# A change to a kernel

A Trainium2 kernel in raw Bass. Each change is traced through the code before it is run; then its result is given, and at the end why.

## The inputs

From the reference program:

~~~python
D_MODEL = 1024
BATCH = 1
SEQ = 512
DEPTH = 2
HEAD_DIM = 64
N_Q_HEADS = 8
N_KV_HEADS = 2
GQA_GROUP = N_Q_HEADS // N_KV_HEADS
WINDOW = 128
ROPE_THETA = 10000.0
RET_HEADS = 4
RET_QK_DIM = 128
RET_V_DIM = 2 * RET_QK_DIM
RET_CHUNK = 128
RET_THETA = 10000.0
D_FF = 4 * D_MODEL
EPS = 1e-6
ATT_Q = N_Q_HEADS * HEAD_DIM
ATT_KV = N_KV_HEADS * HEAD_DIM
RET_QK = RET_HEADS * RET_QK_DIM
RET_V = RET_HEADS * RET_V_DIM
SPLIT_SIZES = (ATT_Q, ATT_KV, ATT_KV, RET_QK, RET_QK, RET_V, RET_V, D_MODEL, D_MODEL)
W_IN = sum(SPLIT_SIZES)
SPLIT_POINTS = tuple(int(v) for v in np.cumsum(SPLIT_SIZES)[:-1])
GRID_W = 64
CTX_LEN = 256
D_MIX = D_MODEL
D_MLSTM = D_MIX // 2
D_NA = D_MIX - D_MLSTM
H_MLSTM = D_MLSTM // HEAD_DIM
H_NA = D_NA // HEAD_DIM
N_GATE = 4 * H_MLSTM
D_IN = 4 * D_MLSTM + 3 * D_NA + N_GATE
MLSTM_CHUNK = 64
NA_ROWS_MAX = 8
NA_COLS = 16
D_FF_2 = 4 * D_MODEL
N_MOD = 6
ROPE_BASE = 10000.0
F_BIAS_LO = 3.0
F_BIAS_HI = 6.0
_drawn_inputs = setup_inputs
def setup_inputs(seed=0):
    out = dict(first_inputs(seed))
    for name, value in second_inputs(seed + 1).items():
        if name != "x":
            out[name + "_2"] = value
    return out
def setup_inputs(seed=0):
    import zlib
    import numpy as np
    out = dict(_drawn_inputs(seed))
    spreads = {}
    factors = {'sinks': 6.938,
     'norm1_g_2': 5.777,
     'mlstm_norm_g_2': 8.0,
     'rpb_2': 8.0,
     'norm2_g_2': 4.381,
     'final_g_2': 2.844}
    for name, (base, spread) in spreads.items():
        noise = np.random.default_rng([zlib.crc32(name.encode()), seed]).standard_normal(out[name].shape)
        drawn = base * np.exp(spread * noise) if base else spread * noise
        out[name] = jnp.asarray(drawn.astype(out[name].dtype))
    for name, factor in factors.items():
        out[name] = (out[name] * factor).astype(out[name].dtype)
    return out
~~~

## The kernel

This version passes the check below. Parts that the changes do not touch are left out, as marked.

~~~python
P = 128
D_MODEL, SEQ, DEPTH = 1024, 512, 2
KT = D_MODEL // P
HALF_KT = KT // 2
TT = SEQ // P
D_FF = 4 * D_MODEL
QUARTERS = D_FF // D_MODEL
EPS = 1e-6
HEAD = 64
WINDOW = 128
ATT_HEADS, ATT_GROUPS = 8, 2
ATT_Q, ATT_KV = 512, 128
RET_HEADS, RET_QK, RET_V = 4, 128, 256
CTX = 256
ALL = CTX + SEQ
# ... lines 16 to 21 left out
RING, RAW = 4, 2
# ... lines 23 to 26 left out
SEVENS = (0,)
BLOCK_FF, HALF_BLOCKS = 4, D_FF // 512 - 2
# ... lines 29 to 75 left out
    at = np.cumsum([0, ATT_Q, ATT_KV, ATT_KV, RET_HEADS * RET_QK, RET_HEADS * RET_QK,
                    RET_HEADS * RET_V, RET_HEADS * RET_V, D_MODEL])
# ... lines 78 to 105 left out
        first = {"q": 0, "k": 512, "v": 1024, "o": 1536, "nq": 2048, "nk": 2560, "nv": 3072}
# ... lines 107 to 149 left out
def hybrid_then_dit(nc, dram, out):
# ... lines 151 to 153 left out
    F, R = mybir.dt.float32, mybir.dt.float32r
# ... lines 155 to 158 left out
    def sb(name, at, shape, dt=F):
# ... lines 160 to 187 left out
    DYN = 135 * KB
# ... lines 189 to 292 left out
    t_hi = sb("t_hi", DYN, [2, 7, ALL // 2], R)
    t_lo = sb("t_lo", DYN + 21 * KB, [2, 7, ALL // 2], R)
    t_sum = sb("t_sum", DYN + 42 * KB, [3, ALL // 2])
    hid = sb("hid", DYN + 54 * KB, [2 * ALL])
# ... lines 297 to 308 left out
    with ctx:
# ... lines 310 to 318 left out
        hi_ready, lo_ready, chunk_used = sem("hi_ready"), sem("lo_ready"), sem("chunk_used")
        bank_read = [sem(f"bank_read{j}") for j in range(RING)]
# ... lines 321 to 339 left out
        v2_ready, uhi_ready, ulo_ready = sem("v2_ready"), sem("uhi_ready"), sem("ulo_ready")
# ... lines 341 to 352 left out
        token_sums, tokens_hi, tokens_lo = sem("token_sums"), sem("tokens_hi"), sem("tokens_lo")
        seventh_ready, seventh_read = sem("seventh_ready"), sem("seventh_read")
# ... lines 355 to 374 left out
        X, C = slice(CTX, ALL), slice(0, CTX)
        FIRST_MOD = 2 * DEPTH
# ... lines 377 to 385 left out
        RB_X, RB_C = 5, 6
# ... lines 387 to 414 left out
        def sevens_before(L):
            return sum(l in SEVENS for l in range(L))
        def tiles_before(L):
            return DEPTH * N_MLP + sum(KT if l in SEVENS else N_MLP for l in range(L))
        def squares_before(L):
            return (DEPTH + L) * N_MLP
        def wide_half(need_ctx):
            return (ALL if need_ctx else SEQ) // 2
        def pair_of(L, b, m):
            return b * BLOCK_FF + (sevens_before(L) * HALF_BLOCKS * BLOCK_FF + m)
        def sums_of(L, b, e):
# ... lines 426 to 432 stand in the diff
            return [(hp, c, t) for hp in range(H2 // 2) for c, n in ((0, TT), (1, CT if need_ctx else 0)) for t in range(n)]
        def x_units(u, units):
            return sum(1 for hp, c, t in units[:u] if not c)
        def place(u, need_ctx):
            return (2 if need_ctx else 3) * u + 1
        def tiles_after(u, units, need_ctx, late, late_last):
            end = [4 * c + 3 + (late if c + 1 < N_TILES else late_last) for c in range(N_TILES)]
# ... lines 440 to 489 left out
        def _(pool):
            def lower(g, j):
                pool.wait_ge(hi_ready, g * RING + (j + 1))
                for a in range(0, KT * P, LOWER):
                    c = slice(a, a + LOWER)
                    last = nc.gpsimd.tensor_tensor(w_lo[:, j, c], w_raw[:, j % RAW, c], w_hi[:, j, c].bitcast(F), ALU.subtract)
# ... lines 496 to 594 left out
        def _(pe):
# ... lines 596 to 603 left out
            def arrive(g, j, more=0):
                pe.wait_ge(lo_ready, g * RING + (j + 1 + more))
                pe.wait_ge(bank_read[j], g + 2)
            def first_chunk(g, j, n):
# ... lines 608 to 614 left out
                last.then_inc(chunk_used, 1)
# ... lines 616 to 622 left out
            def chunk(g, j, rhs_hi, rhs_lo, pads=0):
                arrive(g, j, pads)
                product(g, j, ps[:, j, :], rhs_hi, rhs_lo).then_inc(chunk_used, 1 + pads)
# ... lines 626 to 650 left out
            with pe.Fori(0, DEPTH) as l:
# ... lines 652 to 697 left out
                half(0, 1).then_inc(chunk_used, 1)
                pe.wait_ge(v_done, l + 1)
                for u in range(N_ATT):
# ... lines 701 to 718 left out
                    if c < N_ATT:
                        half(j, 1).then_inc(chunk_used, 1)
# ... lines 721 to 771 left out
                half(0, 1).then_inc(chunk_used, 1)
# ... lines 773 to 782 left out
                for j in range(RING):
# ... lines 784 to 786 left out
                    product(g0 + G_WA, j, ps[:, 4 + j, :], o_hi, o_lo, range(4, 8)).then_inc(chunk_used, 1)
# ... lines 788 to 792 left out
                with pe.Fori(0, 2) as i:
                    for j in range(RING):
# ... lines 795 to 802 left out
                        last.then_inc(chunk_used, 1)
# ... lines 804 to 811 left out
                def down(q):
                    with pe.Fori(0, 2) as i:
                        for j in range(RING):
# ... lines 815 to 821 left out
                            last.then_inc(chunk_used, 1)
# ... lines 823 to 843 left out
            def sums_2(n, need_ctx):
                second = tokens_of(parts_of(need_ctx)[1])
                for one in range(2):
# ... lines 847 to 850 left out
                    for t in second:
                        last = nc.tensor.matmul(ps[:, 7, t:t + 1], squares_2[one * (KT - 1)][:, t * P:(t + 1) * P], ones[:, 0:1],
                                                start=(one == 0 and t == second[0]), stop=(one == 1), skip_group_check=True)
                last.then_inc(sq_used, 1)
            def spread_2(n, need_ctx):
                second = tokens_of(parts_of(need_ctx)[1])
                pe.wait_ge(diag_ready, n + 1)
                nc.tensor.matmul(ps[:, AHEAD_2[n - FIRST_MOD - 1], 0:len(second) * P], ones, diag_2[:, second[0]:ST, :].rearrange("p t q -> p (t q)"),
# ... lines 859 to 899 left out
            def normed(g, j, need_ctx):
                arrive(g, j)
                for k in range(KT):
                    last = blocks_2(j, k, c_hi[:, k, :], c_lo[:, k, :], need_ctx)
                last.then_inc(chunk_used, 1)
            def first_normed(g, need_ctx, n):
                first, second = parts_of(need_ctx)
                def first_block(j, k):
                    if k == 0:
                        arrive(g, j)
                    block_2(ps[:, 4 + j, 0:CTX] if need_ctx else ps[:, j, 0:CTX], j, k, c_hi[:, k, :], c_lo[:, k, :], first)
                ahead_ramp(n, need_ctx, [(j, k) for j in range(RING - 1) for k in range(KT)], first_block)
                for k in range(KT):
                    pe.wait_ge(hlo_ready, tiles_at(n, second) + k + 1)
                    for j in range(RING - 1):
                        last = block_2(ps[:, j, :] if need_ctx else ps[:, j, CTX:SEQ], j, k, c_hi[:, k, :], c_lo[:, k, :], second)
                        if k == KT - 1:
                            last.then_inc(chunk_used, 1)
                normed(g, RING - 1, need_ctx)
            def hidden_chunk(g, j, done, need_ctx):
                arrive(g, j)
                for k in range(KT):
                    pe.wait_ge(ulo_ready, done + (k + 1))
                    last = blocks_2(j, k, u2_hi[:, k, :], u2_lo[:, k, :], need_ctx)
                last.then_inc(chunk_used, 1)
            def hidden_down(g, q, L, need_ctx):
# ... lines 926 to 936 stand in the diff
                    nc.tensor.matmul(ps[:, bank, 0:wide], hi[:, w], t_l, start=False, stop=False, skip_group_check=True)
# ... lines 938 to 977 stand in the diff
                    up_after_sevens(L, b, g + b * 2, need_ctx)
                    down_by_sevens(L, b, g + b * 2, need_ctx)
                up_after_sevens(L, HALF_BLOCKS, g + 2 * HALF_BLOCKS, need_ctx)
                for j in range(RING):
                    normed(g + 2 * HALF_BLOCKS + 1, j, need_ctx)
            def hidden_last(g, L, n, need_ctx):
                first, second = parts_of(need_ctx)
                done = tiles_before(L) + (0 if L in SEVENS else (QUARTERS - 1) * KT)
                for j in range(RING):
                    hidden_chunk(g, j, done, need_ctx)
                for j in range(RING - 2):
                    hidden_chunk(g + 1, j, done, need_ctx)
                for j in range(RING - 2, RING):
                    arrive(g + 1, j)
# ... lines 992 to 994 left out
                for j in range(RING - 2, RING):
                    for k in range(KT):
                        last = block_2(ps[:, j, 0:second.stop - second.start], j, k, u2_hi[:, k, :], u2_lo[:, k, :], second)
# ... lines 998 to 1003 left out
                    last.then_inc(chunk_used, 1)
# ... lines 1005 to 1010 left out
            def attention(L, need_ctx, first, g0):
                def blocks(p):
                    return 2 * KT if has_ctx(p, need_ctx) and (L, p) != (1, 2) else KT
                def parts(p, a):
                    g, j, end = g0 + p // RING, p % RING, blocks(p)
                    if a >= end:
                        return
                    if a == 0:
                        pe.wait_ge(lo_ready, g * RING + j + 1)
                        if p >= 2:
                            pe.wait_ge(bank_read[(p - 2) % RING], g0 + (p - 2) // RING + 3)
                    if a == KT and p >= 1:
                        pe.wait_ge(bank_read[(p - 1) % RING], g0 + (p - 1) // RING + 3)
                    for i in range(a, a + 4):
                        last = one_block(p, i)
                    if a + 4 == end:
                        last.then_inc(chunk_used, 1)
# ... lines 1028 to 1034 left out
                def finish(p):
                    if p in BY_TOKEN:
                        src = zm[:, Z_TILES.index(p) % 2, :] if STREAM_2[p][0] == "v" else zn[:, :]
                        to_tokens(src, L * len(BY_TOKEN) + BY_TOKEN.index(p), p % 2, 2)
                def roped(*tiles):
                    pe.wait_ge(rope_2, L * len(ROTATED) + max(ROTATED.index(AT[one]) for one in tiles) + 1)
# ... lines 1041 to 1057 left out
                for k in range(KT):
                    pe.wait_ge(hlo_ready, tiles_at(FIRST_MOD + 2 * L, X) + k + 1)
                    for p in range(2):
                        last = one_block(p, k)
                        if k == KT - 1:
                            last.then_inc(chunk_used, 1)
                for p in range(2, FILLS[0][0]):
                    for q in range(blocks(p) // 4):
                        parts(p, 4 * q)
# ... lines 1067 to 1074 left out
                for v in range(SLOTS):
# ... lines 1076 to 1078 left out
                    second = max(1, n // 2 - 1)
                    third = min(n - 1, second + max(1, n // 4))
# ... lines 1081 to 1104 left out
            def neighborhood(L, need_ctx, g0, parts, finish):
# ... lines 1106 to 1194 left out
                for i, u in enumerate(rest):
                    if u + 1 < len(units):
                        scores(u + 1)
                    if i:
                        share = early[(i - 1) * len(early) // (len(rest) - 1):i * len(early) // (len(rest) - 1)]
                        for c, k, part in share:
# ... lines 1201 to 1205 left out
                            if (c, k, part) == early[0]:
                                last.then_inc(chunk_used, 3)
# ... lines 1208 to 1221 left out
                for c in range(2):
                    for part in both:
                        last = out_block(c, KT - 1, part)
                    last.then_inc(chunk_used, 1)
                for c in range(2, KT - 2):
# ... lines 1227 to 1236 left out
                    last.then_inc(chunk_used, 1)
# ... lines 1238 to 1244 left out
                for c in range(KT - 2, KT):
# ... lines 1246 to 1254 left out
                    last.then_inc(chunk_used, 1)
# ... lines 1256 to 1297 left out
            def mlstm_results(L, v, first):
# ... lines 1299 to 1304 left out
                fresh = [True, True]
# ... lines 1306 to 1363 left out
        def _(act):
# ... lines 1365 to 1574 left out
            def ahead_tail(n, need_ctx, L, col, done):
                first, second = parts_of(need_ctx)
# ... lines 1577 to 1618 left out
            def normed(n, second, L, col):
                for k in range(KT):
                    act.wait_ge(hf_ready, tiles_at(n, X) - FIRST_H * KT + (k + 1))
                    at = L * ADA + col + k
                    nc.scalar.activation(c_hi[:, k, second], hf_2[:, k % 2, second], ACT.Identity, bias=mod[:, 0, at:at + 1]).then_inc(hhi_ready, 1)
# ... lines 1624 to 1651 left out
            def gate_columns(L):
# ... lines 1653 to 1656 left out
                nc.scalar.activation(wkey_t[:, :, :, :], weight[:, :, 0:2, 0:H2], ACT.Copy).then_inc(key_copied, 1)
            def attention(L, need_ctx, first, g0):
                heads = (ST - first) * 2
                def take(p, then_split=True):
# ... lines 1661 to 1663 left out
                    act.wait_ge(chunk_used, g * RING + (j + 1))
                    if kind in ("q", "k", "v", "nv"):
                        z = Z_TILES.index(p)
                        if z >= 2:
                            before = Z_TILES[z - 2]
                            if before in ROTATED:
                                act.wait_ge(rope_2, L * len(ROTATED) + ROTATED.index(before) + 1)
                            else:
                                act.wait_ge(bank_read[before % RING], g0 + before // RING + 3)
                    if kind in ("q", "k"):
                        if has_ctx(p, need_ctx):
                            nc.scalar.activation((qm if kind == "q" else km)[:, hp, C], c_bank, ACT.Copy)
                        nc.scalar.activation(zm[:, z % 2, X], x_bank, ACT.Copy).then_inc(bank_read[j], 1)
                    elif kind == "v":
                        nc.scalar.activation(zm[:, z % 2, C], c_bank, ACT.Copy)
                        nc.scalar.activation(zm[:, z % 2, X], x_bank, ACT.Copy).then_inc(z_ready, 1)
                    elif kind == "nv":
# ... lines 1681 to 1684 left out
                        nc.scalar.activation(zn[:, X].rearrange("p (c r) -> p c r", r=GRID_ROWS),
                                             x_bank.rearrange("p (r c) -> p c r", c=GRID_W), ACT.Copy).then_inc(z_ready, 1)
# ... lines 1687 to 1690 left out
                    elif kind in ("nq", "nk"):
# ... lines 1692 to 1699 left out
                        nc.scalar.activation(one, bank, ACT.Copy).then_inc(bank_read[j], 1)
# ... lines 1701 to 1717 left out
                def keys_by_token(hp):
# ... lines 1719 to 1721 left out
                    nc.scalar.activation(k_tok[:, :, :].rearrange("p t d -> p (t d)"), ps[:, 3:5, :].rearrange("p b t -> p (b t)")[:, 0:ALL],
                                         ACT.Copy, scale=HEAD ** -0.5).then_inc(ktok_copied, 1)
                def squares_of(hp):
                    act.wait_ge(ln_p, (L * PAIRS + hp) * 2 + 1)
                    nc.scalar.activation(hq[:, first:ST, :, :], hs[:, hp % 2, first:ST, :, :], ACT.Square).then_inc(ln_a, 1)
# ... lines 1727 to 1729 left out
                def upper(hp):
                    act.wait_ge(yu_ready, L * 4 + (hp + 1))
                    nc.scalar.activation(ym_hi[:, hp, first * P:ALL], qm[:, hp, first * P:ALL], ACT.Copy).then_inc(yhi_ready, 1)
# ... lines 1733 to 1791 left out
                def context_scores(u):
# ... lines 1793 to 1798 left out
                    nc.scalar.activation(sn[:, u % 2, :, NA_KEYS:NA_KEYS + CTX], ps[:, 3:5, NA_KEYS:NA_KEYS + CTX], ACT.Copy,
                                         scale=HEAD ** -0.5).then_inc(nsc_done, 1)
                def by_key(u):
# ... lines 1802 to 1805 left out
                    nc.scalar.activation(pn[:, :, 0:wide], ps[:, 5:7, 0:wide], ACT.Copy).then_inc(pt_copied, 1)
                def output_upper(u):
                    hp, c, t = units[u]
                    act.wait_ge(pv_ready, unit0 + (u + 1))
                    if c:
                        nc.scalar.activation(yn_hi[hp][:, C], ps[:, 7, 0:CTX], ACT.Copy).then_inc(ohi_ready, 1)
                        return
                    nc.scalar.activation(by_row(yn_hi[hp][:, X]), by_column(ps[:, 7, :]), ACT.Copy).then_inc(ohi_ready, 1)
# ... lines 1814 to 1848 left out
            for L in range(DEPTH):
# ... lines 1850 to 1855 left out
                normed(FIRST_MOD + 2 * L, X, L, 0)
# ... lines 1857 to 1861 left out
                normed(FIRST_MOD + 2 * L + 1, parts_of(need_ctx)[1], L, 3 * KT)
                lo = first * P
                def up_2(q):
                    with act.Fori(0, 2) as i:
                        g = g0 + q * 4 + i + G_UP
                        for j in range(RING):
                            act.wait_ge(chunk_used, g * RING + (j + 1))
# ... lines 1869 to 1872 left out
                            act.wait_ge(v2_ready, q * KT + i * 4 + (squares_before(L) + j + 1))
                            nc.scalar.activation(u2_hi[:, ds(i * 4 + j, 1), lo:ALL].rearrange("p o t -> p (o t)"), hf_2[:, j % 2, lo:ALL], ACT.Copy).then_inc(uhi_ready, 1)
                def split_parts(g, j, pair):
                    act.wait_ge(chunk_used, g * RING + (j + 1))
                    act.wait_ge(part_sums, pair * 4 + 4)
                    nc.scalar.activation(s_hi[j][:, :], s_raw[:, :], ACT.Copy).then_inc(parts_hi, 1)
                    nc.scalar.activation(w_hi[:, j, :], w_raw[:, j % RAW, :], ACT.Copy).then_inc(hi_ready, 1)
# ... lines 1880 to 1905 stand in the diff
                    positive(g, 0)
                    split(g, 0)
                    block_of_sevens(L, 0, g)
                    with act.Fori(1, HALF_BLOCKS) as b:
                        block_of_sevens(L, b, g + b * 2)
                    last, two, before = g + 2 * HALF_BLOCKS, 2 * wide_half(need_ctx), (QUARTERS - 1) * KT
                    for i in range(KT):
                        at, j = last + i // RING, i % RING
                        if i:
                            if i >= 2:
                                act.wait_ge(ulo_ready, tiles_before(L) + i - 1)
                            positive(at, j)
                            split(at, j)
                        act.wait_ge(v2_ready, squares_before(L) + before + i + 1)
                        nc.scalar.activation(u2_hi[:, i, lo:ALL], hid[:, i % 2 * two:(i % 2 + 1) * two], ACT.Copy).then_inc(uhi_ready, 1)
# ... lines 1921 to 1929 left out
                done = g0 + G_UP + 4 * QUARTERS - 2
                for k in range(KT - 2):
                    split(done + k // RING, k % RING)
                    square_2(k, 0 if need_ctx else CT, done)
                ahead_tail(FIRST_MOD + 2 * L + 2, need_ctx, L + 1, 0, done)
        @block.vector
        def _(dve):
# ... lines 1937 to 1948 left out
            def lower(n, k, gain):
                dve.wait_ge(hhi_ready, n * KT + (k + 1))
                nc.vector.scalar_tensor_tensor(h_lo[:, k, :], x[:, k, :], gain[:, k:k + 1], h_hi[:, k, :].bitcast(F),
                                               ALU.mult, ALU.subtract).then_inc(hlo_ready, 1)
# ... lines 1953 to 1971 left out
            with dve.Fori(0, DEPTH) as l:
# ... lines 1973 to 1985 left out
                def rope(n, g, j, cos, sin, dst):
                    dve.wait_ge(bank_read[j], g + 3)
                    if not isinstance(n, int) or n:
# ... lines 1989 to 2015 left out
                def output_lower(u):
# ... lines 2017 to 2020 left out
                    nc.vector.tensor_tensor(o_lo[at], ps[rows, 7, 0:2 * P].rearrange("p (e q) -> p e q", e=2),
                                            o_hi[at].bitcast(F), ALU.subtract).then_inc(olo_ready, 1)
# ... lines 2023 to 2102 left out
                with dve.Fori(0, 2) as i:
                    g = g0 + i + G_RG
                    def ret_lower(j):
                        dve.wait_ge(rhi_ready, l * KT + i * 4 + (j + 1))
                        one = (slice(None), ds(i * 4 + j, 1), slice(None))
                        nc.vector.tensor_tensor(r_lo[one].rearrange("p o t -> p (o t)"), tmp_2[:, j % 2, :],
                                                r_hi[one].rearrange("p o t -> p (o t)").bitcast(F), ALU.subtract).then_inc(rlo_ready, 1)
                    for j in range(RING):
                        dve.wait_ge(chunk_used, g * RING + (j + 1))
# ... lines 2112 to 2126 left out
                with dve.Fori(0, 2) as i:
                    for m in range(RING):
                        (ga, ja), (gb, jb), (gy, jy) = [(g0 + i * 3 + (G_MIX + c // RING), c % RING) for c in range(3 * m, 3 * m + 3)]
                        one = (slice(None), ds(i * 4 + m, 1), slice(None))
                        for g, j, dst in ((ga, ja, stage), (gb, jb, stage_2)):
                            dve.wait_ge(chunk_used, g * RING + (j + 1))
# ... lines 2133 to 2137 left out
                        dve.wait_ge(chunk_used, gy * RING + (jy + 1))
# ... lines 2139 to 2147 left out
                        nc.vector.tensor_tensor(mix_lo[one].rearrange("p o t -> p (o t)"), tmp_2[:, m % 2, :],
                                                mix_hi[one].rearrange("p o t -> p (o t)").bitcast(F), ALU.subtract).then_inc(mlo_ready, 1)
                    dve.wait_ge(mlo_ready, l * KT + i * 4 + RING)
                for k in range(KT):
                    j = k % RING
                    dve.wait_ge(chunk_used, (g0 + G_OUT) * RING + (k + 1))
# ... lines 2154 to 2179 left out
                def up(q, i):
                    g = g0 + q * 4 + i + G_MLP
                    last_quarter = isinstance(q, int)
                    def hidden_lower(j):
                        dve.wait_ge(uhi_ready, l * N_MLP + q * KT + i * 4 + (j + 1))
                        one = (slice(None), ds(i * 4 + j, 1), slice(None))
                        nc.vector.tensor_tensor(u_lo[one].rearrange("p o t -> p (o t)"), tmp[:, j % 2, :],
                                                u_hi[one].rearrange("p o t -> p (o t)").bitcast(F), ALU.subtract).then_inc(ulo_ready, 1)
# ... lines 2188 to 2290 left out
            def ahead_tail(n, m, need_ctx, L, gain, col, g, at, x_banks, c_banks):
                a, add = n - FIRST_MOD - 1, n - FIRST_MOD
                k6, k7 = KT - 2, KT - 1
                first, second = parts_of(need_ctx)
# ... lines 2295 to 2350 left out
            def modulated(n, m, second, L, gain, col):
                if n == FIRST_MOD:
# ... lines 2353 to 2356 left out
                    parts = ((X, x[:, :, :], 0, ps[:, RB_X, :]),)
                else:
                    second_diagonal(n, second)
                    parts = ((second, x[:, :, second.start - CTX:SEQ], 0, ps[:, AHEAD_2[n - FIRST_MOD - 1], 0:second.stop - second.start]),)
# ... lines 2361 to 2411 left out
            def gate_sums(L, between, values):
# ... lines 2413 to 2439 left out
                nc.vector.tensor_tensor(gap[fw, :, :], key[fw, :, :], ends(fw, 0, ST, P - 1), ALU.subtract).then_inc(decay_v, 1)
                nc.vector.tensor_tensor(gap[bw, :, :], key[bw, :, :], ends(bw, 0, ST, 0), ALU.subtract).then_inc(decay_v, 1)
                nc.vector.tensor_tensor(gap[fq, 1:ST, :], ends(fw, 0, ST - 1, P - 1), top[fw, 1:ST, :], ALU.subtract).then_inc(decay_v, 1)
                nc.vector.tensor_tensor(gap[bq, 2:ST - 1, :], ends(bw, 3, ST, 0), top[bw, 2:ST - 1, :], ALU.subtract).then_inc(decay_v, 1)
                nc.vector.tensor_tensor(gap[bq, 0:1, :], ends(bw, 1, 2, 0), top[bw, 0:1, :], ALU.subtract).then_inc(decay_v, 1)
# ... lines 2445 to 2447 left out
            def neighborhood(L, need_ctx, first, g0):
# ... lines 2449 to 2458 left out
                def lower(u):
                    hp, c, t = units[u]
                    dve.wait_ge(ohi_ready, DEPTH * N_ATT + L * H2 + group(u, units, need_ctx) + 1)
                    if c:
                        nc.vector.tensor_tensor(yn_lo[hp][:, C], ps[:, 7, 0:CTX], yn_hi[hp][:, C].bitcast(F), ALU.subtract).then_inc(olo_ready, 1)
                        return
                    nc.vector.tensor_tensor(by_row(yn_lo[hp][:, X]), by_column(ps[:, 7, :]), by_row(yn_hi[hp][:, X].bitcast(F)),
                                            ALU.subtract).then_inc(olo_ready, 1)
# ... lines 2467 to 2503 left out
            def mlstm(L, first, g0):
# ... lines 2505 to 2591 left out
                def lower(hp):
                    c = slice(first * P, ALL)
                    dve.wait_ge(yhi_ready, L * 4 + (hp + 1))
                    nc.vector.tensor_tensor(ym_lo[:, hp, c], qm[:, hp, c], ym_hi[:, hp, c].bitcast(F), ALU.subtract).then_inc(ylo_ready, 1)
# ... lines 2596 to 2632 left out
            def add_to_stream(g, j, k, at, need_ctx):
                dve.wait_ge(chunk_used, g * RING + (j + 1))
# ... lines 2635 to 2639 left out
            def add_last(g, k, at, m, L, need_ctx, first, x_bank, c_bank):
                if k >= 2:
                    add_square_2(m, k - 1, first)
                dve.wait_ge(chunk_used, g * RING + k + 1)
# ... lines 2644 to 2652 left out
            for L in range(DEPTH):
# ... lines 2654 to 2658 left out
                dve.wait_ge(chunk_used, g0 * RING + 1)
# ... lines 2660 to 2683 left out
                def hidden(q):
                    with dve.Fori(0, 2) as i:
                        g = g0 + q * 4 + i + G_UP
                        def hidden_lower_2(j):
                            done = q * KT + i * 4 + (tiles_before(L) + j + 1)
                            dve.wait_ge(uhi_ready, done)
                            one = (slice(None), ds(i * 4 + j, 1), slice(lo, ALL))
                            nc.vector.tensor_tensor(u2_lo[one].rearrange("p o t -> p (o t)"), hf_2[:, j % 2, lo:ALL],
                                                    u2_hi[one].rearrange("p o t -> p (o t)").bitcast(F), ALU.subtract).then_inc(ulo_ready, 1)
                        for j in range(RING):
# ... lines 2694 to 2696 left out
                            nc.vector.tensor_tensor(hf_2[:, j % 2, lo:ALL], sq_2[:, j % 2, lo:ALL], sq_2[:, j % 2, lo:ALL], ALU.mult).then_inc(v2_ready, 1)
# ... lines 2698 to 2701 left out
                wide = wide_half(need_ctx)
                def part_sums_of(g, j, pair):
                    a11, a12, a21, a22 = [w_raw[:, j % RAW, a * QUAD:(a + 1) * QUAD] for a in range(4)]
                    s3, s2, s4 = [s_raw[:, a * QUAD:(a + 1) * QUAD] for a in range(3)]
                    dve.wait_ge(raw_ready[j % RAW], g * 32 + 16 * (j // RAW + 1))
                    if not isinstance(pair, int) or pair:
                        dve.wait_ge(parts_free, pair)
                    nc.vector.tensor_tensor(s3, a11, a21, ALU.subtract).then_inc(part_sums, 1)
                    nc.vector.tensor_tensor(a21, a21, a22, ALU.add).then_inc(part_sums, 1)
                    dve.wait_ge(part_sums, pair * 4 + 1)
# ... lines 2712 to 2738 stand in the diff
                    if need_ctx:
                        nc.vector.scalar_tensor_tensor(cx[:, k, :], ps[:, bank, 0:CTX], mod[:, 1, at:at + 1], cx[:, k, :], ALU.mult, ALU.add)
                    return nc.vector.scalar_tensor_tensor(x[:, k, 0:c], ps[:, bank, wide - c:wide], mod[:, 0, at:at + 1], x[:, k, 0:c], ALU.mult, ALU.add)
                def onto_second(k, bank):
# ... lines 2743 to 2790 stand in the diff
                    mlp_by_sevens(g0 + G_UP)
                else:
                    with dve.Fori(0, QUARTERS - 1) as q:
                        hidden(q)
                        with dve.Fori(0, 2) as i:
                            for j in range(RING):
                                add_to_stream(g0 + q * 4 + i + (G_UP + 2), j, i * 4 + j, L * ADA + 5 * KT, need_ctx)
                    hidden(QUARTERS - 1)
                done = g0 + G_UP + 4 * QUARTERS - 2
                for k in range(KT - 2):
                    add_last(done, k, L * ADA + 5 * KT, 2 * L + 2, L, need_ctx, 0 if need_ctx else CT, k % RING, 4 + k % RING)
                ahead_tail(FIRST_MOD + 2 * L + 2, FIRST_H + 2 * L + 2, need_ctx, L + 1, V_N1, 0, done, L * ADA + 5 * KT, (2, 3), (6, 7))
# ... lines 2803 to 2875 left out
~~~

## The check

Each version is built for the chip and then run in the instruction-level simulator with its race detector on. The run must end, and the outputs must be finite and agree with the reference within bounds. A version can fail by a data race, a semaphore race, a deadlock, NaN or inf, wrong values, a read of memory that it has not written, or a refusal by the build. The simulator fills memory that was never written with NaN and refuses most reads of bytes that still belong to an earlier tile.

## Change 1, to the kernel above

~~~diff
--- before.py
+++ after.py
@@ -426,7 +426,11 @@
             return b * 2 + (sevens_before(L) * HALF_BLOCKS * 2 + e)
         def down_at(g, m):
             return (g + 1, m + 1) if m + 1 < RING else (g + 2, 0)
-        SEVEN_BANKS = ((1, 2, 5), (3, 7, 6))
+        SEVEN_BANKS = ((1, 2, 5), (3, 7, 6), (0, 4, 5), (3, 7, 6))
+        SEVENTHS = ((0, 1), (0, 5), (1, 1), (1, 5), (0, 2), (0, 3), (0, 6), (1, 2), (0, 7), (1, 3), (1, 6), (2, 1), (1, 7), (2, 5),
+                    (2, 6), (2, 3), (2, 7), (2, 2), (3, 1), (3, 5), (3, 6), (3, 3), (3, 7), (3, 2))
+        def sevenths(L, b, m, i):
+            return b * len(SEVENTHS) + (sevens_before(L) * HALF_BLOCKS * len(SEVENTHS) + SEVENTHS.index((m, i)) + 1)
         def has_ctx(p, need_ctx):
             return need_ctx or STREAM_2[p][0] not in ("q", "o", "nq")
         def natt_units(need_ctx):
@@ -926,11 +930,9 @@
                 with pe.Fori(0, 2) as i:
                     for j in range(RING):
                         hidden_chunk(g + i, j, q * KT + tiles_before(L), need_ctx)
-            def seventh(bank, j, main, part, quad, wide, fresh, sums):
+            def seventh(bank, j, main, part, quad, wide, fresh):
                 hi, lo = (w_hi[:, j, :], w_lo[:, j, :]) if main else (s_hi[j], s_lo[j])
                 for e in range(2):
-                    if sums:
-                        pe.wait_ge(tokens_lo, sums[e])
                     w = slice(part * QUAD + e * P, part * QUAD + (e + 1) * P)
                     t_h, t_l = t_hi[:, e, quad, 0:wide], t_lo[:, e, quad, 0:wide]
                     nc.tensor.matmul(ps[:, bank, 0:wide], hi[:, w], t_h, start=(fresh and e == 0), stop=False, skip_group_check=True)
@@ -938,40 +940,82 @@
                     last = nc.tensor.matmul(ps[:, bank, 0:wide], lo[:, w], t_h, start=False, stop=(e == 1), skip_group_check=True)
                 return last
             def down_by_sevens(L, b, g, need_ctx):
-                wide = wide_half(need_ctx)
+                wide, n = wide_half(need_ctx), sums_of(L, b, 1) * 4
+                def first(m):
+                    at, j = down_at(g, m)
+                    arrive(at, j)
+                    if m == 0:
+                        pe.wait_ge(bank_read[2], g + 3)
+                        pe.wait_ge(tokens_lo, n + 1)
+                    if m == 1:
+                        pe.wait_ge(bank_read[3], g + 3)
+                    if m == 2:
+                        pe.wait_ge(bank_read[0], g + 4)
+                    if m == 3:
+                        pe.wait_ge(bank_read[2], g + 4)
+                        pe.wait_ge(seventh_read, sevenths(L, b, 1, 3))
+                    seventh(SEVEN_BANKS[m][0], j, True, 0, 0, wide, True).then_inc(seventh_ready, 1)
+                def second(m):
+                    if m == 0:
+                        pe.wait_ge(tokens_lo, n + 3)
+                    seventh(SEVEN_BANKS[m][1], down_at(g, m)[1], True, 1, 2, wide, True).then_inc(seventh_ready, 1)
+                def third(m):
+                    pe.wait_ge(seventh_read, sevenths(L, b, m, 5))
+                    seventh(SEVEN_BANKS[m][2], down_at(g, m)[1], False, 2, 3, wide, False).then_inc(seventh_ready, 1)
+                def fourth(m):
+                    pe.wait_ge(seventh_read, sevenths(L, b, m, 7))
+                    seventh(SEVEN_BANKS[m][0], down_at(g, m)[1], True, 3, 6, wide, False).then_inc(chunk_used, 1)
+                def fifth(m):
+                    if m == 0:
+                        pe.wait_ge(tokens_lo, n + 2)
+                    if m == 2:
+                        pe.wait_ge(seventh_read, sevenths(L, b, 0, 3))
+                    seventh(SEVEN_BANKS[m][2], down_at(g, m)[1], True, 2, 4, wide, True).then_inc(seventh_ready, 1)
+                def sixth(m):
+                    pe.wait_ge(seventh_read, sevenths(L, b, m, 1))
+                    if m == 0:
+                        pe.wait_ge(tokens_lo, n + 4)
+                    seventh(SEVEN_BANKS[m][0], down_at(g, m)[1], False, 1, 5, wide, False).then_inc(seventh_ready, 1)
+                def last_one(m):
+                    pe.wait_ge(seventh_read, sevenths(L, b, m, 6))
+                    seventh(SEVEN_BANKS[m][0], down_at(g, m)[1], False, 0, 1, wide, False).then_inc(seventh_ready, 1)
                 normed(g + 1, 0, need_ctx)
-                for m in range(BLOCK_FF):
-                    at, j = down_at(g, m)
-                    done = pair_of(L, b, m) * 6
-                    sums = [sums_of(L, b, e) * 2 for e in range(2)]
-                    run, second, third = SEVEN_BANKS[m % 2]
-                    arrive(at, j)
-                    if m < 2:
-                        pe.wait_ge(bank_read[m + 2], g + 3)
-                    else:
-                        pe.wait_ge(bank_read[m - 1], g + 4)
-                        pe.wait_ge(seventh_read, pair_of(L, b, m - 1) * 6)
-                    seventh(run, j, True, 0, 0, wide, True, None if m else [n + 1 for n in sums]).then_inc(seventh_ready, 1)
-                    seventh(third, j, True, 2, 4, wide, True, None if m else [n + 2 for n in sums]).then_inc(seventh_ready, 1)
-                    pe.wait_ge(seventh_read, done + 1)
-                    seventh(run, j, False, 1, 5, wide, False, None).then_inc(seventh_ready, 1)
-                    pe.wait_ge(seventh_read, done + 2)
-                    seventh(third, j, False, 2, 3, wide, False, None).then_inc(seventh_ready, 1)
-                    pe.wait_ge(seventh_read, done + 3)
-                    seventh(run, j, False, 0, 1, wide, False, None).then_inc(seventh_ready, 1)
-                    seventh(second, j, True, 1, 2, wide, True, None).then_inc(seventh_ready, 1)
-                    pe.wait_ge(seventh_read, done + 5)
-                    seventh(run, j, True, 3, 6, wide, False, None).then_inc(chunk_used, 1)
+                first(0)
+                fifth(0)
+                first(1)
+                fifth(1)
+                second(0)
+                third(0)
+                sixth(0)
+                second(1)
+                last_one(0)
+                third(1)
+                fourth(0)
+                sixth(1)
+                first(2)
+                last_one(1)
+                fifth(2)
+                fourth(1)
+                sixth(2)
+                third(2)
+                last_one(2)
+                second(2)
+                fourth(2)
+                first(3)
+                fifth(3)
+                sixth(3)
+                third(3)
+                last_one(3)
+                second(3)
+                fourth(3)
             def up_after_sevens(L, b, g, need_ctx):
-                for j in range(1, RING):
-                    if j == 1:
-                        pe.wait_ge(bank_read[3], g + 2)
-                        pe.wait_ge(seventh_read, pair_of(L, b, -1) * 6)
-                    if j == 2:
-                        pe.wait_ge(seventh_read, pair_of(L, b, 0) * 6)
-                    if j == 3:
-                        pe.wait_ge(bank_read[0], g + 3)
-                    normed(g, j, need_ctx)
+                pe.wait_ge(seventh_read, sevenths(L, b - 1, 2, 3))
+                normed(g, 1, need_ctx)
+                pe.wait_ge(seventh_read, sevenths(L, b - 1, 3, 3))
+                normed(g, 2, need_ctx)
+                pe.wait_ge(bank_read[0], g + 3)
+                pe.wait_ge(seventh_read, sevenths(L, b - 1, 3, 2))
+                normed(g, 3, need_ctx)
             def mlp_by_sevens(L, g, need_ctx):
                 down_by_sevens(L, 0, g, need_ctx)
                 with pe.Fori(1, HALF_BLOCKS) as b:
@@ -1880,26 +1924,42 @@
                 def tokens_upper(L, b, e):
                     n, wide = sums_of(L, b, e), wide_half(need_ctx)
                     act.wait_ge(token_sums, n * 4 + 2)
-                    nc.scalar.activation(t_hi[:, e, 0:4, 0:wide], hid[:, 0:4 * wide].rearrange("p (q t) -> p q t", q=4), ACT.Copy).then_inc(tokens_hi, 1)
+                    nc.scalar.activation(t_hi[:, e, 1:4, 0:wide], hid[:, wide:4 * wide].rearrange("p (q t) -> p q t", q=3), ACT.Copy).then_inc(tokens_hi, 1)
                     act.wait_ge(token_sums, n * 4 + 4)
-                    nc.scalar.activation(t_hi[:, e, 4:7, 0:wide], t_sum[:, :, 0:wide], ACT.Copy).then_inc(tokens_hi, 1)
+                    nc.scalar.activation(t_hi[:, e, 5:7, 0:wide], t_sum[:, 1:3, 0:wide], ACT.Copy).then_inc(tokens_hi, 1)
+                def tokens_upper_first(L, b, e):
+                    n, wide = sums_of(L, b, e), wide_half(need_ctx)
+                    act.wait_ge(v2_ready, b * BLOCK_FF + (squares_before(L) + 2 * e + 1))
+                    nc.scalar.activation(t_hi[:, e, 0, 0:wide], hid[:, 0:wide], ACT.Copy).then_inc(tokens_hi, 1)
+                    act.wait_ge(token_sums, n * 4 + 1)
+                    nc.scalar.activation(t_hi[:, e, 4, 0:wide], t_sum[:, 0, 0:wide], ACT.Copy).then_inc(tokens_hi, 1)
                 def positive(g, j):
                     at = j % 2 * 2 * wide_half(need_ctx)
                     act.wait_ge(chunk_used, g * RING + (j + 1))
                     if need_ctx:
                         nc.scalar.activation(hid[:, at:at + CTX], ps[:, 4 + j, 0:CTX], ACT.Relu)
                     nc.scalar.activation(hid[:, at + ALL - SEQ - lo:at + ALL - lo], ps[:, j, :], ACT.Relu).then_inc(bank_read[j], 1)
+                    act.wait_ge(bank_read[j], g + 3)
+                    one = hid[:, at:at + 2 * wide_half(need_ctx)]
+                    nc.scalar.activation(one, one, ACT.Square).then_inc(v2_ready, 1)
                 def block_of_sevens(L, b, g):
-                    for j in range(1, RING):
-                        if j == 2:
-                            act.wait_ge(tokens_lo, sums_of(L, b, 1) * 2)
-                        positive(g, j)
-                        split_parts(g, j, pair_of(L, b, j - 1))
-                        if j % 2:
-                            tokens_upper(L, b, j // 2)
-                    act.wait_ge(tokens_lo, sums_of(L, b, 2) * 2)
+                    positive(g, 1)
+                    split_parts(g, 1, pair_of(L, b, 0))
+                    tokens_upper_first(L, b, 0)
+                    tokens_upper(L, b, 0)
+                    act.wait_ge(tokens_lo, sums_of(L, b, 1) * 4)
+                    positive(g, 2)
+                    tokens_upper_first(L, b, 1)
+                    split_parts(g, 2, pair_of(L, b, 1))
+                    positive(g, 3)
+                    if isinstance(b, int):
+                        tokens_upper(L, b, 1)
+                    split_parts(g, 3, pair_of(L, b, 2))
+                    if not isinstance(b, int):
+                        tokens_upper(L, b, 1)
+                    act.wait_ge(tokens_lo, sums_of(L, b, 2) * 4)
                     positive(g + 1, 0)
-                    split_parts(g + 1, 0, pair_of(L, b, RING - 1))
+                    split_parts(g + 1, 0, pair_of(L, b, 3))
                     for m in range(BLOCK_FF):
                         split(*down_at(g, m))
                 def mlp_by_sevens(L, g):
@@ -2712,27 +2772,30 @@
                     nc.vector.tensor_tensor(s2, a22, s3, ALU.subtract).then_inc(part_sums, 1)
                     dve.wait_ge(part_sums, pair * 4 + 3)
                     nc.vector.tensor_tensor(s4, a12, s2, ALU.subtract).then_inc(part_sums, 1)
-                def squared(g, j):
-                    one = hid[:, j % 2 * 2 * wide:(j % 2 + 1) * 2 * wide]
-                    dve.wait_ge(bank_read[j], g + 3)
-                    nc.vector.tensor_tensor(one, one, one, ALU.mult).then_inc(v2_ready, 1)
+                def first_token_sum(b, e):
+                    n = sums_of(L, b, e)
+                    dve.wait_ge(v2_ready, b * BLOCK_FF + (squares_before(L) + 2 * e + 1))
+                    nc.vector.tensor_tensor(t_sum[:, 0, 0:wide], hid[:, wide:2 * wide], hid[:, 0:wide], ALU.subtract).then_inc(token_sums, 1)
+                    dve.wait_ge(tokens_hi, n * 4 + 1)
+                    nc.vector.tensor_tensor(t_lo[:, e, 0, 0:wide], hid[:, 0:wide], t_hi[:, e, 0, 0:wide].bitcast(F), ALU.subtract).then_inc(tokens_lo, 1)
+                    dve.wait_ge(tokens_hi, n * 4 + 2)
+                    nc.vector.tensor_tensor(t_lo[:, e, 4, 0:wide], t_sum[:, 0, 0:wide], t_hi[:, e, 4, 0:wide].bitcast(F),
+                                            ALU.subtract).then_inc(tokens_lo, 1)
                 def token_sums_of(b, e):
-                    n, done = sums_of(L, b, e), squares_before(L) + 2 * e
-                    b11, b12, b21, b22 = [hid[:, a * wide:(a + 1) * wide] for a in range(4)]
+                    n = sums_of(L, b, e)
+                    b12, b21, b22 = [hid[:, a * wide:(a + 1) * wide] for a in range(1, 4)]
                     t1, t2, t4 = [t_sum[:, a, 0:wide] for a in range(3)]
-                    dve.wait_ge(v2_ready, b * BLOCK_FF + (done + 1))
-                    nc.vector.tensor_tensor(t1, b12, b11, ALU.subtract).then_inc(token_sums, 1)
-                    dve.wait_ge(v2_ready, b * BLOCK_FF + (done + 2))
+                    dve.wait_ge(v2_ready, b * BLOCK_FF + (squares_before(L) + 2 * e + 2))
                     nc.vector.tensor_tensor(b12, b22, b12, ALU.subtract).then_inc(token_sums, 1)
                     dve.wait_ge(token_sums, n * 4 + 1)
                     nc.vector.tensor_tensor(t2, b22, t1, ALU.subtract).then_inc(token_sums, 1)
                     dve.wait_ge(token_sums, n * 4 + 3)
                     nc.vector.tensor_tensor(t4, b21, t2, ALU.subtract).then_inc(token_sums, 1)
-                    dve.wait_ge(tokens_hi, n * 2 + 1)
-                    nc.vector.tensor_tensor(t_lo[:, e, 0:4, 0:wide], hid[:, 0:4 * wide].rearrange("p (q t) -> p q t", q=4),
-                                            t_hi[:, e, 0:4, 0:wide].bitcast(F), ALU.subtract).then_inc(tokens_lo, 1)
-                    dve.wait_ge(tokens_hi, n * 2 + 2)
-                    nc.vector.tensor_tensor(t_lo[:, e, 4:7, 0:wide], t_sum[:, :, 0:wide], t_hi[:, e, 4:7, 0:wide].bitcast(F),
+                    dve.wait_ge(tokens_hi, n * 4 + 3)
+                    nc.vector.tensor_tensor(t_lo[:, e, 1:4, 0:wide], hid[:, wide:4 * wide].rearrange("p (q t) -> p q t", q=3),
+                                            t_hi[:, e, 1:4, 0:wide].bitcast(F), ALU.subtract).then_inc(tokens_lo, 1)
+                    dve.wait_ge(tokens_hi, n * 4 + 4)
+                    nc.vector.tensor_tensor(t_lo[:, e, 5:7, 0:wide], t_sum[:, 1:3, 0:wide], t_hi[:, e, 5:7, 0:wide].bitcast(F),
                                             ALU.subtract).then_inc(tokens_lo, 1)
                 def onto_first(k, bank):
                     at, c = L * ADA + 5 * KT + k, wide - (CTX if need_ctx else 0)
@@ -2743,48 +2806,90 @@
                     at = L * ADA + 5 * KT + k
                     return nc.vector.scalar_tensor_tensor(x[:, k, SEQ - wide:SEQ], ps[:, bank, 0:wide], mod[:, 0, at:at + 1], x[:, k, SEQ - wide:SEQ],
                                                           ALU.mult, ALU.add)
-                def sevens_onto(b, g, m):
-                    at, j = down_at(g, m)
-                    done = pair_of(L, b, m) * 6
-                    run, second, third = SEVEN_BANKS[m % 2]
-                    dve.wait_ge(seventh_ready, done + 1)
-                    onto_first(2 * m, run).then_inc(seventh_read, 1)
-                    dve.wait_ge(seventh_ready, done + 2)
-                    onto_second(2 * m + 1, third).then_inc(seventh_read, 1)
-                    dve.wait_ge(seventh_ready, done + 3)
-                    onto_second(2 * m, run).then_inc(seventh_read, 1)
-                    dve.wait_ge(seventh_ready, done + 4)
-                    dve.wait_ge(seventh_read, done + 3)
-                    onto_second(2 * m, third).then_inc(seventh_read, 1)
-                    dve.wait_ge(seventh_ready, done + 5)
-                    onto_second(2 * m + 1, run).then_inc(seventh_read, 1)
-                    if m == 0:
-                        squared(g + 1, 0)
-                    dve.wait_ge(seventh_ready, done + 6)
-                    onto_first(2 * m, second).then_inc(seventh_read, 1)
-                    dve.wait_ge(chunk_used, at * RING + (j + 1))
-                    onto_first(2 * m + 1, run).then_inc(bank_read[j], 1)
+                def onto_stream(b, g):
+                    def first(m):
+                        dve.wait_ge(seventh_ready, sevenths(L, b, m, 1))
+                        onto_first(2 * m, SEVEN_BANKS[m][0]).then_inc(seventh_read, 1)
+                    def second(m):
+                        dve.wait_ge(seventh_ready, sevenths(L, b, m, 2))
+                        dve.wait_ge(seventh_read, sevenths(L, b, m, 1))
+                        onto_first(2 * m, SEVEN_BANKS[m][1]).then_inc(seventh_read, 1)
+                    def third(m):
+                        dve.wait_ge(seventh_ready, sevenths(L, b, m, 3))
+                        if m:
+                            dve.wait_ge(seventh_read, sevenths(L, b, m, 6 if m > 1 else 5))
+                        onto_second(2 * m, SEVEN_BANKS[m][2]).then_inc(seventh_read, 1)
+                    def fourth(m):
+                        at, j = down_at(g, m)
+                        dve.wait_ge(chunk_used, at * RING + (j + 1))
+                        onto_first(2 * m + 1, SEVEN_BANKS[m][0]).then_inc(bank_read[j], 1)
+                    def fifth(m):
+                        dve.wait_ge(seventh_ready, sevenths(L, b, m, 5))
+                        onto_second(2 * m + 1, SEVEN_BANKS[m][2]).then_inc(seventh_read, 1)
+                    def sixth(m):
+                        dve.wait_ge(seventh_ready, sevenths(L, b, m, 6))
+                        if m < 2:
+                            dve.wait_ge(seventh_read, sevenths(L, b, m, 3))
+                        onto_second(2 * m, SEVEN_BANKS[m][0]).then_inc(seventh_read, 1)
+                    def last_one(m):
+                        dve.wait_ge(seventh_ready, sevenths(L, b, m, 7))
+                        onto_second(2 * m + 1, SEVEN_BANKS[m][0]).then_inc(seventh_read, 1)
+                    first(0)
+                    fifth(0)
+                    first(1)
+                    fifth(1)
+                    second(0)
+                    third(0)
+                    sixth(0)
+                    second(1)
+                    last_one(0)
+                    third(1)
+                    fourth(0)
+                    sixth(1)
+                    first(2)
+                    last_one(1)
+                    fifth(2)
+                    fourth(1)
+                    sixth(2)
+                    third(2)
+                    last_one(2)
+                    second(2)
+                    fourth(2)
+                    first(3)
+                    fifth(3)
+                    sixth(3)
+                    third(3)
+                    last_one(3)
+                    second(3)
+                    fourth(3)
                 def block_of_sevens(b, g):
-                    for j in range(1, RING):
-                        part_sums_of(*down_at(g, j - 1), pair_of(L, b, j - 1))
-                        squared(g, j)
-                        if j % 2:
-                            token_sums_of(b, j // 2)
-                    part_sums_of(*down_at(g, RING - 1), pair_of(L, b, RING - 1))
-                    for m in range(BLOCK_FF):
-                        sevens_onto(b, g, m)
+                    def parts(m):
+                        part_sums_of(*down_at(g, m), pair_of(L, b, m))
+                    parts(0)
+                    first_token_sum(b, 0)
+                    token_sums_of(b, 0)
+                    if isinstance(b, int):
+                        first_token_sum(b, 1)
+                        parts(1)
+                        token_sums_of(b, 1)
+                        parts(2)
+                    else:
+                        parts(1)
+                        first_token_sum(b, 1)
+                        parts(2)
+                        token_sums_of(b, 1)
+                    parts(3)
+                    onto_stream(b, g)
                 def lower_tile(i):
                     dve.wait_ge(uhi_ready, tiles_before(L) + i + 1)
                     nc.vector.tensor_tensor(u2_lo[:, i, lo:ALL], hid[:, i % 2 * 2 * wide:(i % 2 + 1) * 2 * wide],
                                             u2_hi[:, i, lo:ALL].bitcast(F), ALU.subtract).then_inc(ulo_ready, 1)
                 def mlp_by_sevens(g):
-                    squared(g, 0)
                     block_of_sevens(0, g)
                     with dve.Fori(1, HALF_BLOCKS) as b:
                         block_of_sevens(b, g + b * 2)
                     last = g + 2 * HALF_BLOCKS
                     for i in range(1, KT):
-                        squared(last + i // RING, i % RING)
                         lower_tile(i - 1)
                     lower_tile(KT - 1)
                 if L in SEVENS:
~~~

### Trace

1. The diff, hunk by hunk.
 - Helpers: `SEVEN_BANKS` gets one row per m: (1,2,5), (3,7,6), (0,4,5), (3,7,6). `SEVENTHS` and `sevenths` number the events on `seventh_ready` and `seventh_read`, 24 per block.
 - PE: `seventh` loses its token waits; `down_by_sevens` is interleaved; `up_after_sevens` waits by event number.
 - ACT: `positive` squares `hid` in place and increments `v2_ready`; the token upper parts come in four `tokens_hi` steps; the order in a block is new.
 - DVE: `squared` is gone; `first_token_sum` is new, with two of the four `tokens_lo` steps, the other two in `token_sums_of`; `onto_stream` replaces `sevens_onto`; the parts and sums are reordered by `isinstance(b, int)`.

2. Does the PE issue order match `SEVENTHS`? The increments on `seventh_ready` run: first0 1, fifth0 2, first1 3, fifth1 4, second0 5, third0 6, sixth0 7, second1 8, last0 9, third1 10, sixth1 11, first2 12, last1 13, fifth2 14, sixth2 15, third2 16, last2 17, second2 18, first3 19, fifth3 20, sixth3 21, third3 22, last3 23, second3 24. The list has the same pairs at the same places. The DVE sequence is the same, so `seventh_read` has the same numbering. `fourth` uses `chunk_used` and `bank_read[j]`, in chunk order (g+1,1), (g+1,2), (g+1,3), (g+2,0).

3. Are the banks free in a block? A read of chunk (g,j) leaves `bank_read[j]` at g+3.
 - m=0: `arrive(g+1,1)` waits `bank_read[1]` >= g+3, which frees 1 and 5; bank 2 has its own wait.
 - m=1: `arrive(g+1,2)` frees 6; `bank_read[3]` >= g+3 frees 3 and 7.
 - m=2: `bank_read[0]` >= g+4 is the read of (g+1,0), freeing 0 and 4; bank 5 waits for (0,3), its last reader.
 - m=3: `bank_read[2]` >= g+4 is fourth(1) out of bank 3; the wait on (1,3)=10 covers bank 6, and bank 7's read (1,2)=8.

4. Are they free for the next chunks? With g'=g+2, j=1 writes 1 and 5: `arrive` needs g+4 on `bank_read[1]`, fourth(0), and (2,3) covers 5. j=2 writes 2 and 6: (3,3)=22 covers both. j=3 writes 3 and 7: `bank_read[0]` >= g'+3 is fourth(3), and (3,2)=24 covers 7. `normed(g'+1, 0)` writes 0 and 4: fourth(2) was waited through `bank_read[3]` and (2,2)=18 is below 24. No bank is shared by a reader and a writer.

5. Does a running bank survive its intermediate reads? Sixth waits (m,1), last waits (m,6), fourth waits (m,7), third waits (m,5). Only the first product has `start`, and each bank holds one open group. By the Trainium skill's page on PSUM, `first_mm` clears the whole bank's bits; no second group sits there to be harmed. Parts and quads (0,0), (1,5), (0,1), (3,6), then (2,4), (2,3), and (1,2) are those of the removed lines, as are the destinations.

6. Are the in-place additions to `x` ordered on DVE? Second half of tile 2m is written by third and sixth. For m=0 and 1, sixth waits (m,3). For m=2 and 3, sixth comes first and third waits (m,6). Tile 2m+1's second half is written by fifth and last: PE issues last only after (m,6), which is above (m,5), so `seventh_ready` carries that order. First half of tile 2m: second waits (m,1). `onto_first` covers x 0:128 and `onto_second` 128:512, disjoint with wide=384. Across blocks, the (3,2) and `bank_read` waits cover every earlier write.

7. Who makes the tokens before PE reads them? With n = 4(2b+1), e=0 is complete. n+1 is quad 0 of e=1, n+2 quad 4, n+3 quads 1 to 3, n+4 quads 5 and 6. first(0) waits n+1, fifth(0) n+2, second(0) n+3, sixth(0) n+4. third(0) reads quad 3 after second(0)'s wait. All seven quads are written under both names.

8. Can `hid` or `t_sum` be overwritten early? `first_token_sum` reads b11 and b12 after v2 count 2e+1; the in-place b12 write comes after 2e+2. ACT copies b12 only at `token_sums` n*4+2. The next `positive(g, 2)` waits `tokens_lo` >= (2b+1)*4, all four e=0 steps; `positive(g+1, 0)` waits (2b+2)*4. For e=1, t1 is rewritten only after DVE passed `tokens_hi` n*4+2, and t2 and t4 after n*4+4. `t_hi` in the next block follows `chunk_used` of (g',1), after fourth(3).

9. Is the new Square ordered after the Relus? It waits `bank_read[j]` >= g+3, reached by the x Relu's own increment; the context Relu stands before it on a queue the PSUM page calls strict FIFO. The write and read are fp32 SBUF, legal for ScalarE. Its `v2_ready` increments follow the earlier phase's, which PE and ACT work depends on; layer 1's DVE increments come after `uhi_ready` waits of layer 0. Blocks give 6*4=24 squares, equal to `before`=(4-1)*8. In the closing loop `positive` for i >= 2 waits for `lower_tile(i-2)`.

10. Do ACT and DVE block each other? At b=0: DVE parts0, first0, sums0, first1, parts1, sums1, parts2. ACT: positive1, parts0, upper0, positive2, first upper1, parts1, positive3, upper1, parts2. Each wait is met by something earlier on the other queue. At b=3: DVE parts1, first1, parts2, sums1; ACT first upper1, parts1, positive3, parts2, upper1. parts2 waits for pair 1 to be lowered, which follows ACT's parts1, already possible. parts3 follows parts2 likewise. The pool lines that release `parts_free` are left out.

11. Does PE block with DVE? fourth(0) needs read 9; DVE passes second1 (8) first, already issued. last1 needs read 11, with fourth(0) issued. fourth(1) needs 13, after first2 at 12. fourth(2) needs 17, fourth(3) needs 23. first(2) needs `positive(g+1, 0)`, which needs only tokens and the chunk before first(0); first(3)'s weights need that same chunk. No cycle.

12. Weighing: the riskiest new accesses are the bank 5 restart in fifth(2), closed by the wait on `sevenths(L, b, 0, 3)`, and the reordered sums on `x`, closed by third's wait on event 6 for m > 1. `b - 1` on a loop value is the one new builder expression, with nothing against it. No fault is found; the version is expected to pass.

Verdict before the run: it passes the check (chance of passing: 85 in 100).

### Result

The version passed the check. It also gave the right result on a Trainium2 chip.

## Why change 1 passed

A near version deadlocked:

~~~text
DeadlockException: Deadlock detected!
simulate(): machine quiescent with 38 timeline(s) still parked — deadlock:
  core 0 I-14953: parked on SemWait { wait: SyncWait { sync_type: semaphore, id: 202, ant_name: Some("part_sums"), wait_mode: sem_ge_imm, wait_value: Some(12), wait_reg: None }, receive_overhead_ns: 8 }
  core 0 I-19033: parked on SemWait { wait: SyncWait { sync_type: semaphore, id: 206, ant_name: Some("tokens_hi"), wait_mode: sem_ge_imm, wait_value: Some(7), wait_reg: None }, receive_overhead_ns: 7 }
[cut]
~~~

From that version to this one:

~~~diff
--- before.py
+++ after.py
@@ -1953,6 +1953,9 @@
                     split_parts(g, 2, pair_of(L, b, 1))
                     positive(g, 3)
+                    if isinstance(b, int):
+                        tokens_upper(L, b, 1)
                     split_parts(g, 3, pair_of(L, b, 2))
-                    tokens_upper(L, b, 1)
+                    if not isinstance(b, int):
+                        tokens_upper(L, b, 1)
                     act.wait_ge(tokens_lo, sums_of(L, b, 2) * 4)
                     positive(g + 1, 0)
~~~

The place most open to failure is block 0 on ScalarE, where the two engines must take pair 2 and the second token sums in one order. With an integer `b`, VectorE runs `token_sums_of(b, 1)` and then `parts(2)`. The passing ScalarE code runs `tokens_upper(L, b, 1)` before `split_parts(g, 3, pair_of(L, b, 2))`, under `if isinstance(b, int):`.

The near version called `split_parts` first. It waits `act.wait_ge(part_sums, pair * 4 + 4)`, which is 12 for pair 2. The last four of those increments come from `parts(2)`, which VectorE has not reached. VectorE is still inside `token_sums_of(0, 1)` at `dve.wait_ge(tokens_hi, n * 4 + 3)`; n = 1 gives 7, an increment that `tokens_upper` would supply later on the parked ScalarE. The message prints both waits, `part_sums` 12 and `tokens_hi` 7, so the cycle is pinned.

In the looped blocks VectorE runs `parts(2)` before `token_sums_of(b, 1)`, and ScalarE keeps `split_parts` first, so the orders agree there too. The rule comes from the code and the message: a wait can be met only if its producer is not queued behind a wait on the waiter's own later work.

The trace in hindsight. Step 10 decided it. It set both queues side by side for block 0, "positive3, upper1, parts2" against "sums1, parts2", and for a looped block, "positive3, parts2, upper1" against "parts2, sums1". The near version broke the first of these, the order in block 0. Step 12 names other accesses as riskiest, but step 10 had closed this one.

Steps 2 to 4 recount correctly: 24 events, and `bank_read` at g+3 and g+4.

Step 10 leaves the release of `parts_free` to left-out lines, and step 9 relies on earlier `v2_ready` work partly left out. The pass settles for the simulator both doubts and the `b - 1` expression of step 12. The separate correct run is what speaks for the chip.

To carry over. When a change reorders two engines that exchange several semaphores, write both queues side by side for the peeled first block and for a looped block separately. Compute each wait value and confirm its producer is not behind the partner's parked wait.
